# A change to a kernel

A Trainium2 kernel in raw Bass. Each change is traced through the code before it is run; then its result is given, and at the end why.

## The inputs

From the reference program:

~~~python
D_MODEL = 1024
BATCH = 1
SEQ = 1024
DEPTH = 1
N_META = 16
GRID_W = 64
BRANCH_W = D_MODEL // 2
D_MIX = 3 * BRANCH_W
NORM_EPS = 1e-6
NA_HD = 64
NA_HEADS = BRANCH_W // NA_HD
WIN_R = 8
WIN_C = 16
GLA_HEADS = 4
GLA_DV = BRANCH_W // GLA_HEADS
GLA_DK = GLA_DV // 2
GLA_KW = GLA_HEADS * GLA_DK
GLA_LR = 16
GLA_NORMALIZER = 16.0
GLA_CHUNK = 64
GLA_NORM_EPS = 1e-5
RW_N = 64
RW_HEADS = BRANCH_W // RW_N
RW_W_LORA = 64
RW_A_LORA = 64
RW_V_LORA = 32
RW_GN_EPS = 64e-5
CONV_W = 3
NA_COLS = 4 * BRANCH_W
GLA_COLS = 2 * GLA_KW + 2 * BRANCH_W + 2 * GLA_LR
RW_SHIFT_COLS = 3 * BRANCH_W + 2 * RW_W_LORA + 2 * RW_A_LORA
RW_COLS = RW_SHIFT_COLS + BRANCH_W
P_IN = NA_COLS + GLA_COLS + RW_COLS
_first_inputs = first_inputs
_narrow_inputs = first_inputs
DEPTH_2 = 2
N_MIXERS = 2
HEAD_DIM = 64
N_Q_HEADS = D_MODEL // HEAD_DIM
N_KV_HEADS = N_Q_HEADS // 4
GQA_GROUP = N_Q_HEADS // N_KV_HEADS
WINDOW = 128
BLOCK = 128
ROT_DIM = HEAD_DIM // 4
ROPE_THETA = 500000.0
def setup_inputs(seed=0):
    out = dict(first_inputs(seed))
    for name, value in second_inputs(seed + 1).items():
        if name != "x":
            out[name + "_2"] = value
    return out
def setup_inputs(seed=0):
    import zlib
    import numpy as np
    out = dict(_drawn_inputs(seed))
    spreads = {}
    factors = {'attn_sink_2': 64.0, 'lru_b_rgate_2': 55.421, 'lru_b_igate_2': 33.595}
    for name, (base, spread) in spreads.items():
        noise = np.random.default_rng([zlib.crc32(name.encode()), seed]).standard_normal(out[name].shape)
        drawn = base * np.exp(spread * noise) if base else spread * noise
        out[name] = __import__('jax').numpy.asarray(drawn.astype(out[name].dtype))
    for name, factor in factors.items():
        out[name] = (out[name] * factor).astype(out[name].dtype)
    return out
~~~

## The kernel

This version passes the check below. Parts that the changes do not touch are left out, as marked.

~~~python
from contextlib import ExitStack, contextmanager
import numpy as np
import concourse.bass as bass
from concourse import mybir
F32 = mybir.dt.float32
I32 = mybir.dt.int32
U32 = mybir.dt.uint32
ALU = mybir.AluOpType
ACT = mybir.ActivationFunctionType
AX = mybir.AxisListType
P = 128
D = 1024
KD = D // P
# ... lines 14 to 19 left out
NT = SEQ // P
NC = SEQ // CH
# ... lines 22 to 28 left out
WIN_R, WIN_C = 8, 16
RPB_R, RPB_C = 2 * WIN_R - 1, 2 * WIN_C - 1
# ... lines 31 to 36 left out
NE, FF, CAP = 16, 1024, 128
HALF_FF = FF // 2
SLABS = 24
# ... lines 40 to 42 left out
        self.sem, self.n = sem, 0
    def up(self, by=1):
        self.n += by
        return self.sem, by
    def now(self):
        return self.sem, self.n
# ... lines 49 to 59 left out
    def sb(self, name, shape, dt=F32):
        return self.own(name, shape, dt)
    def sem(self, name):
        t = Tally(self.ctx.enter_context(self.nc.semaphore(f"{name}_{self.number}")))
        self.tallies.append(t)
        return t
# ... lines 66 to 68 left out
        for first in [n for n in numbers if n - 1 not in numbers]:
# ... lines 70 to 79 left out
        st = Stage(k, sb, ctx)
# ... lines 81 to 83 left out
    gp, done = k.nc.gpsimd, k.constants_done
# ... lines 85 to 92 left out
        gp.affine_select(out=ap, in_=ap, compare_op=ALU.is_ge, fill=0.0, base=base, pattern=[[col, cols]],
                         channel_multiplier=part).then_inc(*done.up())
# ... lines 95 to 109 left out
def block_one_norm(k, c, ps, io, hnT, sb):
    nc = k.nc
    with stage(k, sb) as st:
        gcol = st.sb("norm_g_cols", [P, KD])
        xt, dump, stat = ([st.sb(f"{n}{u}", [P, w]) for u in range(4)]
                          for n, w in (("x_tile", D), ("squares", D), ("norm_stats", 2)))
        x_in = [st.sem(f"x_in{u}") for u in range(4)]
        g_in, zeroed = st.sem("norm_g_in"), st.sem("hnT_zeroed")
# ... lines 118 to 131 left out
        def scalar(ac):
            for k in range(n + 1):
                if k < n:
                    u, r = k % 4, rows[k]
                    ac.wait_ge(x_in[u].sem, 16 * (k // 4 + 1))
                    ac.activation(dump[u][0:r, :], xt[u][0:r, :], ACT.Square,
                                  accum_out=stat[u][0:r, 0:1]).then_inc(*squared.up())
# ... lines 139 to 181 left out
def project(pe, ps, w, src, spans, banks, out_rows=P):
# ... lines 183 to 195 left out
def attention_branch(k, c, ps, io, hnT, mix, sb):
    nc = k.nc
    with stage(k, sb) as st:
        NP, NR, RING = BW // P, SEQ // CH, 4
# ... lines 200 to 204 left out
        bias = st.sb("na_bias", [P, NP * RPB_R, CH])
        away, edge = st.sb("na_outside", [P, CH]), st.sb("na_edge", [P, 2, CH])
        s_sb, pT, stat = ([st.sb(f"na_{name}{u}", shape) for u in range(3)] for name, shape in (
            ("scores", [P, 512 + META]), ("probs_T", [P, 5, P]), ("stats", [P, 6])))
# ... lines 209 to 212 left out
        projected, copied, sig, gated = st.sem("projected"), st.sem("copied"), st.sem("gate_sigmoid"), st.sem("gated")
        vturned, vcopied = st.sem("v_turned"), st.sem("v_copied")
        scored, chain, maxed, exped, inverted, spread = (st.sem(name) for name in (
# ... lines 216 to 256 left out
        def window(r):
            first = min(max(r - WIN_R // 2, 0), NC - WIN_R)
# ... lines 259 to 333 left out
        def scores_tensor(pe, i):
            (a, b), p, r = lane(i), i // NR, i % NR
            first = X0 + CH * window(r)[0]
# ... lines 337 to 351 left out
        def values_tensor(pe, i):
            (_, b), u, p, r = lane(i), i % 3, i // NR, i % NR
            first = window(r)[0]
# ... lines 355 to 416 left out
        def scalar(ac):
# ... lines 418 to 428 left out
            for i in range(n + 2):
# ... lines 430 to 434 left out
                if i < n:
# ... lines 436 to 438 left out
                    ac.activation(s_sb[u][:, :], s_sb[u][:, :], ACT.Exp, bias=stat[u][:, 2:3],
                                  accum_out=stat[u][:, 3:4]).then_inc(*exped.up())
# ... lines 441 to 521 left out
def gla_branch(k, c, ps, io, hnT, mix, sb):
    nc = k.nc
    with stage(k, sb) as st:
# ... lines 525 to 528 left out
        gd, up = st.sb("gla_gd", [48, COLS]), st.sb("gla_up", [48, 2 * P])
# ... lines 530 to 535 left out
        S = [st.sb(f"gla_state{d}", [P, NC + 2, P]) for d in range(2)]
# ... lines 537 to 541 left out
        lowered, logged, logsig, zeroed, summed = (st.sem(n) for n in (
# ... lines 543 to 546 left out
        read, o_copied, squared, rooted, sig, gated, scaled, normed = (st.sem(n) for n in (
# ... lines 548 to 563 left out
        def claim(pe, *name):
            u = number[name]
            before = sum(reads(units[x]) for x in range(u % 3, u, 3))
# ... lines 567 to 575 left out
        def tokens(ch):
# ... lines 577 to 907 left out
        def decay_vector(ve, p, j):
            n, first = len(chunks_of(j)), chunks_of(j)[0]
# ... lines 910 to 1006 left out
def rwkv_branch(k, c, ps, io, hnT, mix, sb):
    nc = k.nc
    with stage(k, sb) as st:
# ... lines 1010 to 1021 left out
        S, eps = st.sb("rw_state", [P, 2, CH]), st.sb("rw_eps", [P, 1])
# ... lines 1023 to 1029 left out
        projected, copied, mixed_in, ranked, lora, tanhed = (st.sem(n) for n in (
# ... lines 1031 to 1035 left out
        mixed_k, bonus_in, bonused, bonus_out, sig, gated = (st.sem(n) for n in (
# ... lines 1037 to 1518 left out
        def lora_scalar(ac, p):
            bank, (sig0, _, sig1, _) = Lane(GROUPS * p).bank, temps(p)[0]
            for i in range(12):
# ... lines 1522 to 1524 left out
                bias = (w0, a0)[which][:, d, p:p + 1]
                if which == 0:
                    ac.activation((sig0, sig1)[d][:, col:col + n], bank[i % 3][:, 0:n], ACT.Sigmoid, bias=bias).then_inc(*lora.up())
                elif j == 0:
                    ac.activation(KB[d][:, 0, slot_b(d)][:, M0:], bank[i % 3][:, 0:META], ACT.Sigmoid,
                                  bias=bias).then_inc(*alpha_meta.up())
                    ac.activation(KB[d][:, 1:1 + (n - META) // CH, slot_b(d)], by_chunk(bank[i % 3][:, META:n]), ACT.Sigmoid,
                                  bias=bias).then_inc(*lora.up())
                else:
                    ac.activation(KB[d][:, col // CH:(col + n) // CH, slot_b(d)], by_chunk(bank[i % 3][:, 0:n]), ACT.Sigmoid,
                                  bias=bias).then_inc(*lora.up())
# ... lines 1536 to 1933 left out
def out_products(pe, ps, blocks, wt, xt, src_in, w_in, used, taken):
    for t in range(NT):
# ... lines 1936 to 1945 left out
        m.then_inc(*used.up())
def block_one_out(k, ps, io, mix, X, sb):
    nc = k.nc
    with stage(k, sb) as st:
# ... lines 1950 to 1954 left out
        stat = st.sb("out_stats", [P, 2])
        src_in, w_in = [st.sem(f"mix_in{i}") for i in range(4)], [st.sem(f"out_w_in{i}") for i in range(6)]
        g_in, h_in, used, taken = st.sem("final_g_in"), [st.sem(f"h_in{i}") for i in range(4)], st.sem("multiplied"), st.sem("added")
# ... lines 1958 to 1966 left out
        def vector(ve):
            ve.wait_ge(g_in.sem, 16)
            for t in range(NT):
                ve.wait_ge(used.sem, t + 1)
# ... lines 1971 to 1982 left out
                ve.scalar_tensor_tensor(X[:, t, :], y[:, :], stat[:, 1:2], g[:, :], ALU.mult, ALU.mult).then_inc(*scaled.up())
        def scalar(ac):
            for t in range(NT):
# ... lines 1986 to 1988 left out
                ac.activation(dump[:, :], y[:, :], ACT.Square, accum_out=stat[:, 0:1]).then_inc(*squared.up())
# ... lines 1990 to 1997 left out
def transpose_x(nc, c, ps, X, xT, st):
    turned, even, odd = st.sem("x_turned"), st.sem("x_even_copied"), st.sem("x_odd_copied")
# ... lines 2000 to 2013 left out
    def scalar(ac):
        for i in range(0, 2 * NT, 2):
            ac.wait_ge(turned.sem, i + 1)
            ac.activation(*part(i), ACT.Copy).then_inc(*even.up())
# ... lines 2018 to 2024 left out
def windowed_attention(k, c, ps, io, X, mix, sb):
    nc = k.nc
    with stage(k, sb) as st:
# ... lines 2028 to 2039 left out
        s_sb, pT, stat = ([st.sb(f"a_{n}{u}", shape) for u in range(3)] for n, shape in (
            ("s", [P, 2, 3 * P + 1]), ("pT", [P, 2, 3 * P]), ("st", [P, 8])))
# ... lines 2042 to 2047 left out
        sunk, scored, chain, maxed, exped, inverted, spread = (st.sem(n) for n in (
# ... lines 2049 to 2133 left out
        def qkv_scalar(ac):
            for m in range(20):
# ... lines 2136 to 2140 left out
                ac.activation(raw[:, h:h + 512], ps[m % 4][:, :], ACT.Copy).then_inc(*raw_copied.up())
                if m == 3:
                    for t in range(NT):
                        ac.wait_ge(vmade.sem, t + 1)
                        ac.activation(vt[:, t, :], ps[6 + t % 2][:, 0:256], ACT.Copy).then_inc(*vtaken.up())
# ... lines 2146 to 2158 left out
        def tensor(pe):
            pe.wait_ge(rotated.sem, 20)
            pe.wait_ge(vtaken.sem, NT)
            for i in range(STEPS):
# ... lines 2163 to 2184 left out
                if 2 <= i < n + 2:
                    u, qb, pair = items[i - 2]
                    for h in range(2):
                        pe.wait_ge(spread.sem, 2 * (i - 2) + h + 1)
                        for z in range(len(blocks_of(qb))):
                            x = pe.transpose(ps[2 * u + h][:, z * P:(z + 1) * P], s_sb[u][:, h, z * P:(z + 1) * P],
                                             c["ident"][:, :])
                        x.then_inc(*p_turned.up())
                if i < n:
# ... lines 2194 to 2196 left out
                    for h, half in enumerate(HALF):
# ... lines 2198 to 2200 left out
        def scalar(ac):
            ac.preload_act_table_set("natural_log_exp_and_others")
            ac.wait_ge(g.sem, g.n)
            for i in range(STEPS):
                if 3 <= i < n + 3:
                    u, qb, pair = items[i - 3]
                    ac.wait_ge(pv.sem, i - 2)
                    ac.activation(oT[:, pair, qb * P:(qb + 1) * P], ps[2 * u][:, 3 * P:], ACT.Copy).then_inc(*o_taken.up())
                if 1 <= i < n + 1:
# ... lines 2210 to 2213 left out
                    for h in range(2):
                        ac.activation(s_sb[u][:, h, 0:w], s_sb[u][:, h, 0:w], ACT.Exp, bias=stat[u][:, 2 + h:3 + h],
                                      accum_out=stat[u][:, 4 + h:5 + h]).then_inc(*exped.up())
                if 2 <= i < n + 2:
                    u, qb, pair = items[i - 2]
                    for h in range(2):
                        ac.wait_ge(p_turned.sem, 2 * (i - 2) + h + 1)
                        ac.activation(pT[u][:, h, 0:width(qb)], ps[2 * u + h][:, 0:width(qb)],
                                      ACT.Copy).then_inc(*p_copied.up())
                t = norm_step(i, 1)
                if t is not None:
# ... lines 2225 to 2227 left out
                    ac.activation(y[(t + 1) % 2][:, :], y[t % 2][:, :], ACT.Square, bias=lst[:, 3:4],
                                  accum_out=lst[:, 4:5]).then_inc(*squared.up())
                    ac.wait_ge(*squared.now())
                    ac.activation(lst[:, 4:5], lst[:, 4:5], ACT.Ln, bias=lst[:, 7:8], scale=1.0 / D).then_inc(*l_chain.up())
                    ac.wait_ge(*l_chain.now())
                    ac.activation(lst[:, 5:6], lst[:, 4:5], ACT.Exp, scale=-0.5).then_inc(*rooted.up())
                t = norm_step(i, 3)
                if t is not None:
                    ac.wait_ge(shifted.sem, t + 1)
                    ac.activation(y[t % 2][:, :], y[t % 2][:, :], ACT.Identity, bias=lst[:, 6:7],
                                  scale=lst[:, 5:6]).then_inc(*normed.up())
        def vector(ve):
            ve.wait_ge(g.sem, g.n)
            ve.wait_ge(rotated.sem, 20)
            for i in range(STEPS):
                if 1 <= i < n + 1:
# ... lines 2244 to 2247 left out
                    for h in range(2):
                        w = width(items[i - 1][1])
                        ve.tensor_scalar(s_sb[u][:, h, 0:w], s_sb[u][:, h, 0:w], stat[u][:, 6 + h:7 + h], None,
                                         ALU.mult).then_inc(*spread.up())
# ... lines 2252 to 2262 left out
                if out_step(i) and out_step(i)[2] == 6:
                    t, half, _ = out_step(i)
                    s = slice(512 * half, 512 * half + 512)
# ... lines 2266 to 2270 left out
                    ve.scalar_tensor_tensor(y[t % 2][:, s], X[:, t, s], ALPHA, ps[6 + half][:, :], ALU.mult, ALU.add,
                                            accum_out=lst[:, half:half + 1]).then_inc(*out_taken.up())
# ... lines 2273 to 2288 left out
        def gpsimd(gp):
            def set_sink(i):
                u, qb, pair = items[i]
                head = 8 * (pair // 4) + pair % 4
                gp.tensor_copy(s_sb[u][:, :, width(qb):width(qb) + 1],
                               sink[:, head:head + 5:4].unsqueeze(2)).then_inc(*sunk.up())
# ... lines 2295 to 2297 left out
            for i in range(STEPS):
# ... lines 2299 to 2303 left out
                if t is not None:
# ... lines 2305 to 2307 left out
                    gp.tensor_tensor(X[:, t, :], y[t % 2][:, :], ln_b[:, :], ALU.add).then_inc(*stored.up())
        setup_gpsimd(nc.gpsimd)
        setup_sync(nc.sync)
        transpose_x(nc, c, ps, X, xT, st)
# ... lines 2312 to 2318 left out
def lru(k, c, ps, io, X, mix, sb):
    nc = k.nc
    with stage(k, sb) as st:
# ... lines 2322 to 2336 left out
        small_in, zeroed, series, grown = st.sem("l_small_in"), st.sem("l_zeroed"), st.sem("l_series"), st.sem("l_series_exp")
        w_in, wg_in, wo_in, ln_in = [st.sem(f"l_w_in{i}") for i in range(3)], st.sem("l_wg_in"), st.sem("l_wo_in"), st.sem("ln_in")
        projected, raw_copied, convolved, gated_in, gates = (st.sem(n) for n in (
            "projected", "raw_copied", "convolved", "gates_in", "gates"))
        logged, scaled_in, decayed, tanhed, moved, united, rooted, first, scanned = (st.sem(n) for n in (
            "logged", "scaled_in", "decayed", "tanhed", "moved", "united", "rooted", "first", "scanned"))
# ... lines 2343 to 2354 left out
        def setup_gpsimd(gp):
            gp.memset(raw[:, :, :], 0.0).then_inc(*zeroed.up())
            gp.wait_ge(*zeroed.now())
            gp.memset(eps[:, :], LN_EPS).then_inc(*zeroed.up())
        def setup_scalar(ac):
            ac.wait_ge(series.sem, 1)
            ac.activation(sm[0][:, :, :], sm[0][:, :, :], ACT.Exp).then_inc(*grown.up())
            ac.wait_ge(zeroed.sem, 2)
# ... lines 2363 to 2388 left out
        def sync(sp):
# ... lines 2390 to 2395 left out
            def gate_weights(n):
                if n:
                    sp.wait_ge(gated_in.sem, 16 * n)
                for q, name in enumerate(("lru_w_rgate_2", "lru_w_igate_2")):
# ... lines 2400 to 2417 left out
        def tensor(pe):
            def blocks(n, kind):
                for x in range(2):
# ... lines 2421 to 2424 left out
                    if kind == 0 and n >= 2 and x == 0:
                        pe.wait_ge(gates.sem, 16 * (n - 1))
# ... lines 2427 to 2430 left out
            def gate_products(n):
# ... lines 2432 to 2434 left out
                for u, (x, z) in enumerate(lanes):
                    for q in range(2):
                        for j, (col, w) in enumerate(HALVES):
                            s = 2 * (2 * u + q) + j
                            if s >= 4:
                                pe.wait_ge(gates.sem, 16 * n + s - 3)
# ... lines 2441 to 2452 left out
            pe.wait_ge(gates.sem, 64)
# ... lines 2454 to 2471 left out
        def scalar(ac):
            def copy_raw(n):
                for x in range(2):
                    if n:
                        ac.wait_ge(convolved.sem, 8 * (n - 1) + 4 * (x + 1))
                    for j, (col, w) in enumerate(HALVES):
                        ac.wait_ge(projected.sem, 8 * n + 2 * x + j + 1)
                        ac.activation(raw[:, x, 2 + col:2 + col + w], ps[2 * x + j][:, :], ACT.Copy).then_inc(*raw_copied.up())
            def gelu_square(n):
                for x in range(2):
                    for j, (col, w) in enumerate(HALVES):
                        ac.wait_ge(projected.sem, 8 * n + 4 + 2 * x + j + 1)
                        ac.activation(gT[:, 2 * n + x, col:col + w], ps[4 + 2 * x + j][:, :], ACT.Square).then_inc(*gsq.up())
            def gelu_sigmoid(n):
                for x in range(2):
                    for j, (col, w) in enumerate(HALVES):
                        s = slice(col, col + w)
# ... lines 2489 to 2491 left out
            def gate_sigmoids(n):
                for u, (x, z) in enumerate(lanes):
# ... lines 2494 to 2496 left out
                    for q, dst in enumerate((rr, ii)):
                        for j, (col, w) in enumerate(HALVES):
                            s = 2 * (2 * u + q) + j
                            ac.wait_ge(gated_in.sem, 16 * n + s + 1)
                            ac.activation(dst[u][:, col:col + w], ps[s % 4][:, :], ACT.Sigmoid,
                                          bias=bg[:, q, z, 2 * n + x:2 * n + x + 1]).then_inc(*gates.up())
            def decays(n):
                for u in range(4):
                    ac.wait_ge(logged.sem, 4 * n + u + 1)
                    ac.activation(aa[u][:, :], rr[u][:, :], ACT.Exp).then_inc(*decayed.up())
# ... lines 2507 to 2530 left out
            for i in range(NT + 1):
                if i < NT:
                    s = lst[i % 2]
                    ac.wait_ge(meaned.sem, i + 1)
                    ac.activation(sq[:, :], y[i % 2], ACT.Square, bias=s[:, 3:4], accum_out=s[:, 4:5]).then_inc(*squared.up())
                    ac.wait_ge(*squared.now())
                    ac.activation(s[:, 4:5], s[:, 4:5], ACT.Ln, bias=eps[:, :], scale=1.0 / D).then_inc(*l_chain.up())
                    ac.wait_ge(*l_chain.now())
                    ac.activation(s[:, 5:6], s[:, 4:5], ACT.Exp, scale=-0.5).then_inc(*rstd.up())
                if i >= 1:
                    s = lst[(i - 1) % 2]
                    ac.wait_ge(shifted.sem, i)
                    ac.activation(y[(i - 1) % 2], y[(i - 1) % 2], ACT.Identity, bias=s[:, 6:7],
                                  scale=s[:, 5:6]).then_inc(*normed.up())
        def vector(ve):
# ... lines 2546 to 2557 left out
            def gelu_poly(n):
                for x in range(2):
                    for j, (col, w) in enumerate(HALVES):
# ... lines 2561 to 2565 left out
            def gelu_end(n):
                for x in range(2):
                    for j, (col, w) in enumerate(HALVES):
# ... lines 2569 to 2574 left out
            for n in range(N):
                for u, (x, z) in enumerate(lanes):
                    ve.wait_ge(gates.sem, 16 * n + 4 * (u + 1))
# ... lines 2578 to 2589 left out
                for u, (x, z) in enumerate(lanes):
                    at = 0 if z == 0 else SEQ - 1
                    back = slice(0, SEQ) if z == 0 else slice(SEQ - 1, None, -1)
                    ve.wait_ge(rooted.sem, 4 * n + u + 1)
                    ve.memset(rr[u][:, at:at + 1], 1.0).then_inc(*first.up())
                    ve.wait_ge(*first.now())
                    ve.wait_ge(scaled_in.sem, 4 * n + u + 1)
                    ve.tensor_tensor(ii[u][:, :], rr[u][:, :], ii[u][:, :], ALU.mult).then_inc(*first.up())
                    ve.wait_ge(*first.now())
# ... lines 2599 to 2605 left out
            for i in range(NT + 2):
                if i < NT:
# ... lines 2608 to 2611 left out
                    for h in range(2):
                        cols = slice(512 * h, 512 * h + 512)
                        ve.scalar_tensor_tensor(y[i % 2][:, cols], X[:, i, cols], ALPHA, ps[2 * (i % 4) + h][:, :], ALU.mult,
                                                ALU.add, accum_out=s[:, h:h + 1]).then_inc(*out_taken.up())
# ... lines 2616 to 2627 left out
        def gpsimd(gp):
            for n in range(N):
                for x in range(2):
                    gp.wait_ge(scanned.sem, 4 * n + 2 * x + 2)
                    gp.tensor_tensor(rr[2 * x][:, :], rr[2 * x][:, :], rr[2 * x + 1][:, :], ALU.add).then_inc(*merged.up())
            gp.wait_ge(ln_in.sem, 32)
            for t in range(NT):
                gp.wait_ge(scaled.sem, t + 1)
                gp.tensor_tensor(X[:, t, :], y[t % 2], ln_b, ALU.add).then_inc(*stored.up())
        setup_sync(nc.sync)
        setup_gpsimd(nc.gpsimd)
        transpose_x(nc, c, ps, X, xT, st)
        setup_scalar(nc.scalar)
        setup_vector(nc.vector)
        sync(nc.sync)
        gpsimd(nc.gpsimd)
        tensor(nc.tensor)
        scalar(nc.scalar)
        vector(nc.vector)
def moe(k, c, ps, io, layer, X, rows, out, sb):
    nc = k.nc
# ... lines 2649 to 2666 stand in the diff
            "used", "sigmoid", "acted", "h_turned", "h_even", "h_odd", "y_even", "y_odd"))
        ln_in, y_in = st.sem("ln_in"), [st.sem(f"y_in{t}") for t in range(NT)]
        total, mean, squared, varied, rooted, flipped, shifted, normed, scaled, stored, out_done = (st.sem(n) for n in (
            "total", "mean", "squared", "varied", "rooted", "flipped", "shifted", "normed", "scaled", "stored", "out_done"))
        def slab(e, i):
            if i < 16:
                h, d = i // 8, i % 8
                w = io["moe_w_gate_up_2"][layer][e][d * P:(d + 1) * P, :]
                return w.rearrange("p (x c) -> p x c", x=2)[:, :, h * HALF_FF:(h + 1) * HALF_FF]
            w = io["moe_w_down_2"][layer][e][(i - 16) * P:(i - 15) * P, :]
            return w.rearrange("p (x c) -> p x c", x=2)
        def sync(sp):
            sp.dma_start(wr[:, :, :], io["moe_w_router_2"][layer].rearrange("(k p) e -> p k e",
                                                                           p=P)).then_inc(*router_in.up(16))
            for e in range(NE):
                for i in range(SLABS):
# ... lines 2683 to 2701 stand in the diff
                    pe.wait_ge(odd.sem, k)
                    for d in range(KD):
# ... lines 2704 to 2716 stand in the diff
                for b in range(KD):
                    m = pe.transpose(ps[4 + b // 4][:, (b % 4) * P:(b % 4) * P + P], xg[:, b * P:(b + 1) * P],
                                     c["ident"][:, :])
                m.then_inc(*x_turned.up())
            def turn_hidden(e, h):
                pe.wait_ge(acted.sem, 4 * e + 2 * h + 2)
                for b in range(4 * h, 4 * h + 4):
                    m = pe.transpose(ps[4 + b // 2 % 2][:, (2 * h + b % 2) * P:(2 * h + b % 2) * P + P],
                                     hid[:, b * P:(b + 1) * P], c["ident"][:, :])
                m.then_inc(*h_turned.up())
            def multiply(e, i, lhsT, banks):
                pe.wait_ge(landed[i].sem, 16 * (e + 1))
                for j in range(2):
# ... lines 2730 to 2735 stand in the diff
                pe.wait_ge(x_odd.sem, e + 1)
                for d in range(KD):
                    multiply(e, d, xs, ps[0:2])
# ... lines 2739 to 2776 stand in the diff
                    ac.wait_ge(used.sem, SLABS * e + 8 * (h + 1))
                    ac.activation(hid[:, HALF_FF * h:HALF_FF * h + HALF_FF], ps[2 * h][:, :],
                                  ACT.Sigmoid).then_inc(*sig.up())
                    ac.wait_ge(h_turned.sem, 2 * e + h + 1)
                    ac.activation(hs[:, 512 * h:512 * h + 256], ps[4][:, 256 * h:256 * h + 256],
                                  ACT.Copy).then_inc(*h_even.up())
                if e < NE - 1:
                    copy_tokens(e + 1)
# ... lines 2785 to 2800 stand in the diff
                    ve.tensor_scalar(stat[u][:, 1:2], stat[u][:, 0:1], -1.0, None, ALU.mult).then_inc(*maxed.up())
# ... lines 2802 to 2856 stand in the diff
                if e:
                    gp.wait_ge(scattered.sem, 16 * e)
                gp.indirect_dma_start(y_rows[:, :], bass.IndirectOffsetOnAxis(ap=tokens[:, e:e + 1], axis=0), ys[:, :],
                                      None, compute_op=ALU.add).then_inc(*scattered.up(16))
            gp.wait_ge(scattered.sem, 16 * NE)
        row = lambda i: ring[:, i, :, :].rearrange("p x c -> p (x c)")
        g, b = xs, hs
        def norm_sync(sp):
            sp.dma_start(g[:, :], io["ln_ffn_g_2"][layer].partition_broadcast(P)).then_inc(*ln_in.up(16))
            sp.dma_start(b[:, :], io["ln_ffn_b_2"][layer].partition_broadcast(P)).then_inc(*ln_in.up(16))
            for t in range(NT):
                sp.dma_start(row(t), y_rows[t * P:(t + 1) * P, :]).then_inc(*y_in[t].up(16))
            if out is not None:
                for t in range(NT):
                    sp.wait_ge(stored.sem, t + 1)
                    sp.dma_start(out[0, t * P:(t + 1) * P, :], X[:, t, :]).then_inc(*out_done.up(16))
                sp.wait_ge(out_done.sem, 16 * NT)
        def norm_vector(ve):
            ve.wait_ge(ln_in.sem, 32)
            for k in range(NT + 3):
                if k < NT:
                    s = stat[k]
                    ve.wait_ge(y_in[k].sem, 16)
                    ve.scalar_tensor_tensor(row(NT + k), X[:, k, :], ALPHA - 1.0, row(k), ALU.mult, ALU.add,
                                            accum_out=s[:, 3:4]).then_inc(*total.up())
# ... lines 2882 to 2897 left out
        def norm_scalar(ac):
            for k in range(NT + 2):
                if k < NT:
                    s = stat[k]
                    ac.wait_ge(mean.sem, k + 1)
                    ac.activation(row(2 * NT + k), row(NT + k), ACT.Square, bias=s[:, 0:1],
                                  accum_out=s[:, 1:2]).then_inc(*squared.up())
# ... lines 2905 to 2908 left out
                if k >= 2:
                    s = stat[k - 2]
                    ac.wait_ge(shifted.sem, k - 1)
                    ac.activation(row(NT + k - 2), row(NT + k - 2), ACT.Identity, bias=s[:, 0:1],
                                  scale=s[:, 2:3]).then_inc(*normed.up())
        def norm_gpsimd(gp):
            gp.wait_ge(ln_in.sem, 32)
            for t in range(NT):
                gp.wait_ge(scaled.sem, t + 1)
                gp.tensor_tensor(X[:, t, :], row(NT + t), b[:, :], ALU.add).then_inc(*stored.up())
# ... lines 2919 to 2943 left out
def program(nc, io, out, mix, rows):
    with ExitStack() as ctx:
        k = Core(nc, ctx)
        ps = [ctx.enter_context(nc.psum_tensor(f"bank{i}", [P, 512], F32)) for i in range(8)]
# ... lines 2948 to 2958 left out
        with phase(nc, k) as own:
            X = own("X", [P, NT, D], F32)
            for stage in (
                lambda sb: block_one_out(k, ps, io, mix, X, sb),
                lambda sb: windowed_attention(k, c, ps, io, X, mix, sb),
                lambda sb: mixer_out(k, ps, io, mix, 8, io["attn_w_o_2"][0], 0, X, sb),
                lambda sb: moe(k, c, ps, io, 0, X, rows, None, sb),
                lambda sb: lru(k, c, ps, io, X, mix, sb),
                lambda sb: mixer_out(k, ps, io, mix, 8, io["lru_w_out_2"][0], 1, X, sb),
                lambda sb: moe(k, c, ps, io, 1, X, rows, out, sb),
# ... lines 2969 to 2971 left out
def rope_tables():
# ... lines 2973 to 2975 left out
    cos, sin, turn = np.ones((P, SEQ), np.float32), np.zeros((P, SEQ), np.float32), np.zeros((P, P), np.float32)
# ... lines 2977 to 3004 left out
~~~

## The check

Each version is built for the chip and then run in the instruction-level simulator with its race detector on. The run must end, and the outputs must be finite and agree with the reference within bounds. A version can fail by a data race, a semaphore race, a deadlock, NaN or inf, wrong values, a read of memory that it has not written, or a refusal by the build. The simulator fills memory that was never written with NaN and refuses most reads of bytes that still belong to an earlier tile.

## Change 1, to the kernel above

~~~diff
--- before.py
+++ after.py
@@ -2649,18 +2649,26 @@
     with stage(k, sb) as st:
         x_rows, y_rows = rows
         ring = st.sb("ring", [P, SLABS, 2, HALF_FF])
-        spare = [st.sb(f"m_spare{i}", [P, KD, P]) for i in range(4)]
+        spare = [st.sb(f"m_spare{i}", [P, KD, P]) for i in range(3)]
         xg, xs, hs = st.sb("m_picked", [P, D]), st.sb("m_picked_T", [P, D]), st.sb("m_hidden_T", [P, FF])
         hid, ys, wr = st.sb("m_hidden", [P, FF]), st.sb("m_ys", [P, D]), st.sb("m_router", [P, KD, NE])
         affT, top = st.sb("m_aff", [NE, SEQ]), st.sb("m_top", [NE, CAP])
         at, atf = st.sb("m_top_at", [NE, CAP], U32), st.sb("m_top_at_float", [NE, CAP])
         gates, tokens = st.sb("m_gates", [P, NE]), st.sb("m_tokens", [P, NE], I32)
-        stat, aff = [st.sb(f"m_st{i}", [P, 6]) for i in range(NT)], [st.sb(f"m_aff_tile{i}", [P, NE]) for i in range(4)]
+        stat, aff = [st.sb(f"m_st{i}", [P, 6]) for i in range(NT)], st.sb("m_aff_tiles", [P, NT, NE + 1])
+        SLOTS, FAST = 4 + NT, 2
+        places, counts = st.sb("m_places", [P, P]), [st.sb(f"m_counts{x}", [P, NT, SLOTS]) for x in range(FAST)]
+        rank, junk, chosen = st.sb("m_rank", [P, FAST, NT]), [st.sb(f"m_junk{i}", [P, 512]) for i in range(4)], st.sb("m_chosen", [P, NT, P])
         landed = [st.sem(f"slab_landed{i}") for i in range(SLABS)]
         router_in, rows_out = st.sem("router_in"), st.sem("rows_out")
         turned, even, odd, logits, maxed, exped, inverted, affed, aff_turned, aff_taken = (st.sem(n) for n in (
             "turned", "even_copied", "odd_copied", "logits", "maxed", "exped", "inverted", "affed", "aff_turned", "aff_taken"))
         topped, top_turned, picked = st.sem("topped"), st.sem("top_turned"), st.sem("picked")
+        zeroed, numbered, placed, places_in = (st.sem(n) for n in ("zeroed", "numbered", "places", "places_in"))
+        spread, ranked, marked, listed = ([st.sem(f"{n}{x}") for x in range(FAST)] for n in (
+            "spread", "ranked", "marked", "listed"))
+        counted, counts_to = st.sem("counted"), [sum((t > 0) + (t > 4) + 2 + t for t in range(n)) for n in range(NT + 1)]
+        COUNTS = (counts_to[NT], counts_to[NT] + 36)
         gathered, scattered = k.swaps[layer]
         x_turned, x_even, x_odd = (st.sem(n) for n in ("x_turned", "x_even", "x_odd"))
         used, sig, acted, h_turned, h_even, h_odd, y_even, y_odd = (st.sem(n) for n in (
@@ -2683,19 +2691,29 @@
                     if e:
                         sp.wait_ge(used.sem, SLABS * (e - 1) + i + 1)
                     sp.dma_start(ring[:, i, :, :], slab(e, i)).then_inc(*landed[i].up(16))
+        def spread_bank(x, t):
+            return ps[(6, 2)[x] + t // 4][:, t % 4 * P:t % 4 * P + P]
+        def spread_tensor(pe, x, t):
+            pe.transpose(spread_bank(x, t), aff[:, t, x:x + 1].broadcast_to([P, P]), c["ident"][:, :]).then_inc(*spread[x].up())
+        def list_tensor(pe, x, bank):
+            for t in range(NT):
+                pe.wait_ge(marked[x].sem, t + 1)
+                m = pe.matmul(bank[:, 0:NE + 1], chosen[:, t, :], aff[:, t, :], start=t == 0, stop=t == NT - 1)
+            m.then_inc(*listed[x].up())
         def tensor(pe):
+            pe.matmul(ps[7][:, 0:P], c["ones"][:, :], c["before"][:, :]).then_inc(*placed.up())
             for k in range(NT + 2):
                 if k < NT:
-                    u = k % 4
-                    if k >= 4:
-                        pe.wait_ge(aff_taken.sem, k - 3)
+                    u = k % 3
+                    if k >= 3:
+                        pe.wait_ge(aff_taken.sem, k - 2)
                     for b in range(KD):
                         m = pe.transpose(ps[2 * u + b // 4][:, (b % 4) * P:(b % 4) * P + P], X[:, k, b * P:(b + 1) * P],
                                          c["ident"][:, :])
                         if b % 4 == 3:
                             m.then_inc(*turned.up())
                 if 1 <= k <= NT:
-                    u = (k - 1) % 4
+                    u = (k - 1) % 3
                     if k == 1:
                         pe.wait_ge(router_in.sem, 16)
                     pe.wait_ge(even.sem, k)
@@ -2704,13 +2722,18 @@
                         m = pe.matmul(ps[2 * u][:, 0:NE], spare[u][:, d, :], wr[:, d, :], start=d == 0, stop=d == KD - 1)
                     m.then_inc(*logits.up())
                 if k >= 2:
-                    u = (k - 2) % 4
+                    u = (k - 2) % 3
                     pe.wait_ge(affed.sem, k - 1)
-                    pe.transpose(ps[2 * u + 1][0:NE, 0:P], aff[u][:, :], c["ident"][:, :]).then_inc(*aff_turned.up())
+                    if k == 2:
+                        pe.wait_ge(places_in.sem, 1)
+                    else:
+                        pe.wait_ge(counted.sem, counts_to[k - 2])
+                    spread_tensor(pe, 0, k - 2)
+                    pe.transpose(ps[2 * u + 1][0:NE, 0:P], aff[:, k - 2, 0:NE], c["ident"][:, :]).then_inc(*aff_turned.up())
             pe.wait_ge(aff_taken.sem, NT)
-            pe.wait_ge(topped.sem, 3 * CAP // 8 + 1)
-            pe.transpose(ps[4][:, 0:NE], atf[:, :], c["ident"][0:NE, 0:NE])
-            pe.transpose(ps[4][:, NE:2 * NE], top[:, :], c["ident"][0:NE, 0:NE]).then_inc(*top_turned.up())
+            for t in range(NT):
+                spread_tensor(pe, 1, t)
+            list_tensor(pe, 0, ps[4])
             pe.wait_ge(picked.sem, 2)
             def turn_tokens(e):
                 pe.wait_ge(gathered.sem, 16 * (e + 1))
@@ -2730,6 +2753,10 @@
                     m = pe.matmul(banks[j][:, :], lhsT[:, (i % 8) * P:(i % 8 + 1) * P], ring[:, i, j, :], start=i % 8 == 0,
                                   stop=i % 8 == KD - 1)
                 m.then_inc(*used.up())
+            def turn_top():
+                pe.wait_ge(topped.sem, 3 * CAP // 8)
+                pe.transpose(ps[2][:, 0:NE], atf[:, :], c["ident"][0:NE, 0:NE])
+                pe.transpose(ps[2][:, NE:2 * NE], top[:, :], c["ident"][0:NE, 0:NE]).then_inc(*top_turned.up())
             turn_tokens(0)
             for e in range(NE):
                 pe.wait_ge(x_even.sem, e + 1)
@@ -2739,38 +2766,52 @@
                 for d in range(KD):
                     if d == 5:
                         turn_hidden(e, 0)
+                    if e == 0 and d == 0:
+                        pe.wait_ge(counted.sem, COUNTS[1])
+                    if e == 0 and d == 4:
+                        list_tensor(pe, 1, ps[7])
                     multiply(e, 8 + d, xs, ps[2:4])
                 pe.wait_ge(h_even.sem, 2 * e + 1)
                 pe.wait_ge(h_odd.sem, 2 * e + 1)
                 if e:
                     pe.wait_ge(y_even.sem, e)
                     pe.wait_ge(y_odd.sem, e)
+                else:
+                    pe.wait_ge(ranked[0].sem, 1)
+                    pe.wait_ge(picked.sem, 4)
                 for d in range(KD):
                     if d == 3:
                         turn_hidden(e, 1)
                     if d == 4:
                         pe.wait_ge(h_even.sem, 2 * e + 2)
                         pe.wait_ge(h_odd.sem, 2 * e + 2)
-                    if d == 6 and e < NE - 1:
+                    if d == 6 and e < NE - 1 and e != FAST - 1:
                         turn_tokens(e + 1)
                     multiply(e, 16 + d, hs, ps[6:8])
+                if e == FAST - 1:
+                    turn_top()
+                    turn_tokens(e + 1)
         def scalar(ac):
             for dst in rows:
                 ac.dma_start(dst.rearrange("(t p) d -> p t d", p=P), X[:, :, :]).then_inc(*rows_out.up(16))
+            ac.wait_ge(placed.sem, 1)
+            ac.activation(places[:, :], ps[7][:, 0:P], ACT.Copy).then_inc(*places_in.up())
             for k in range(NT + 1):
                 if k < NT:
-                    u = k % 4
+                    u = k % 3
                     ac.wait_ge(turned.sem, 2 * k + 1)
                     ac.activation(spare[u][:, 0:4, :], ps[2 * u][:, :].rearrange("p (b t) -> p b t", b=4),
                                   ACT.Copy).then_inc(*even.up())
                 if k >= 1:
-                    u = (k - 1) % 4
+                    u = (k - 1) % 3
                     ac.wait_ge(maxed.sem, 2 * k)
-                    ac.activation(aff[u][:, :], ps[2 * u][:, 0:NE], ACT.Exp, bias=stat[u][:, 1:2],
+                    ac.activation(aff[:, k - 1, 0:NE], ps[2 * u][:, 0:NE], ACT.Exp, bias=stat[u][:, 1:2],
                                   accum_out=stat[u][:, 2:3]).then_inc(*exped.up())
             def copy_tokens(e):
                 ac.wait_ge(x_turned.sem, e + 1)
                 ac.activation(xs[:, 0:512], ps[4][:, :], ACT.Copy).then_inc(*x_even.up())
+                if e == 0:
+                    ac.activation(xs[:, 512:1024], ps[5][:, :], ACT.Copy).then_inc(*x_odd.up())
             copy_tokens(0)
             for e in range(NE):
                 for h in range(2):
@@ -2785,16 +2826,55 @@
                 ac.wait_ge(used.sem, SLABS * (e + 1))
                 if e:
                     ac.wait_ge(scattered.sem, 16 * e)
+                ac.wait_ge(picked.sem, 2 * min(e + 1, FAST + 1))
                 ac.activation(ys[:, 0:512], ps[6][:, :], ACT.Copy, scale=gates[:, e:e + 1]).then_inc(*y_even.up())
+        def count_vector(ve, x, t, first, last, op, weight, slot):
+            n = last - first
+            if counted.n >= 4:
+                ve.wait_ge(counted.sem, counted.n - 3)
+            ve.scalar_tensor_tensor(junk[counted.n % 4][:, 0:n * P].rearrange("p (k j) -> p k j", j=P),
+                                    ps[(6, 2)[x] + first // 4][:, first % 4 * P:first % 4 * P + n * P].rearrange(
+                                        "p (k j) -> p k j", j=P), aff[:, t, x:x + 1],
+                                    weight[:, :].unsqueeze(1).broadcast_to([P, n, P]), op, ALU.mult,
+                                    accum_out=counts[x][:, t, slot:slot + 1]).then_inc(*counted.up())
+        def count_own_vector(ve, x, t):
+            count_vector(ve, x, t, t, t + 1, ALU.is_gt, c["ones"], 2)
+            count_vector(ve, x, t, t, t + 1, ALU.is_equal, c["after"], 3)
+        def count_before_vector(ve, x, t):
+            for i, (first, last) in enumerate(((0, min(t, 4)), (4, t))):
+                if first < last:
+                    count_vector(ve, x, t, first, last, ALU.is_ge, c["ones"], i)
+        def count_behind_vector(ve, x, t):
+            for i, (first, last) in enumerate(((t + 1, 4), (max(t + 1, 4), NT))):
+                if first < last:
+                    count_vector(ve, x, t, first, last, ALU.is_gt, c["ones"], 4 + i)
+        def choose_vector(ve, x):
+            ve.wait_ge(counted.sem, COUNTS[x])
+            ve.tensor_reduce(rank[:, x, :], counts[x][:, :, :], AX.X, ALU.add).then_inc(*ranked[x].up())
+            ve.wait_ge(*ranked[x].now())
+            ve.wait_ge(places_in.sem, 1)
+            for t in range(NT):
+                if x:
+                    ve.wait_ge(listed[x - 1].sem, 1)
+                ve.tensor_scalar(chosen[:, t, :], places[:, :], rank[:, x, t:t + 1], None, ALU.is_equal).then_inc(*marked[x].up())
+        def pick_vector(ve, x, bank):
+            ve.wait_ge(listed[x].sem, 1)
+            ve.tensor_scalar(tokens[:, x:x + 1], bank[:, NE:NE + 1], 0.25, None, ALU.add).then_inc(*picked.up())
+            ve.tensor_copy(gates[:, x:x + 1], bank[:, x:x + 1]).then_inc(*picked.up())
         def vector(ve):
+            ve.tensor_reduce(aff[:, 0, NE:], c["after"][:, :], AX.X, ALU.add).then_inc(*numbered.up())
+            ve.wait_ge(*numbered.now())
+            for t in range(1, NT):
+                ve.tensor_scalar(aff[:, t, NE:], aff[:, 0, NE:], float(P * t), None, ALU.add).then_inc(*numbered.up())
+            ve.wait_ge(zeroed.sem, FAST)
             for k in range(NT + 2):
                 if k < NT:
-                    u = k % 4
+                    u = k % 3
                     ve.wait_ge(turned.sem, 2 * k + 2)
                     ve.tensor_copy(spare[u][:, 4:8, :],
                                    ps[2 * u + 1][:, :].rearrange("p (b t) -> p b t", b=4)).then_inc(*odd.up())
                 if 1 <= k <= NT:
-                    u = (k - 1) % 4
+                    u = (k - 1) % 3
                     ve.wait_ge(logits.sem, k)
                     ve.tensor_reduce(stat[u][:, 0:1], ps[2 * u][:, 0:NE], AX.X, ALU.max).then_inc(*maxed.up())
                     ve.wait_ge(*maxed.now())
@@ -2802,55 +2882,102 @@
                     ve.wait_ge(exped.sem, k)
                     ve.reciprocal(stat[u][:, 3:4], stat[u][:, 2:3]).then_inc(*inverted.up())
                     ve.wait_ge(*inverted.now())
-                    ve.tensor_scalar(aff[u][:, :], aff[u][:, :], stat[u][:, 3:4], None, ALU.mult).then_inc(*affed.up())
+                    ve.tensor_scalar(aff[:, k - 1, 0:NE], aff[:, k - 1, 0:NE], stat[u][:, 3:4], None, ALU.mult).then_inc(*affed.up())
                 if k >= 2:
-                    ve.wait_ge(aff_turned.sem, k - 1)
-                    ve.tensor_copy(affT[:, (k - 2) * P:(k - 1) * P],
-                                   ps[2 * ((k - 2) % 4) + 1][0:NE, 0:P]).then_inc(*aff_taken.up())
-            ve.wait_ge(*aff_taken.now())
-            for i in range(0, CAP, 8):
-                s = slice(i, i + 8)
-                if i:
-                    ve.wait_ge(*topped.now())
+                    t = k - 2
+                    ve.wait_ge(aff_turned.sem, t + 1)
+                    ve.tensor_copy(affT[:, t * P:t * P + P], ps[2 * (t % 3) + 1][0:NE, 0:P]).then_inc(*aff_taken.up())
+                    ve.wait_ge(spread[0].sem, t + 1)
+                    count_before_vector(ve, 0, t)
+                    count_own_vector(ve, 0, t)
+                    for i in range(t):
+                        count_vector(ve, 0, i, t, t + 1, ALU.is_gt, c["ones"], 4 + t)
+            choose_vector(ve, 0)
+            pick_vector(ve, 0, ps[4])
+            ve.wait_ge(spread[1].sem, NT)
+            for t in range(NT):
+                count_before_vector(ve, 1, t)
+                count_own_vector(ve, 1, t)
+                count_behind_vector(ve, 1, t)
+            choose_vector(ve, 1)
+            def round_of_eight(i):
+                s = slice(8 * i, 8 * i + 8)
+                ve.wait_ge(*(topped if i else aff_taken).now())
                 ve.max(top[:, s], affT[:, :]).then_inc(*topped.up())
                 ve.wait_ge(*topped.now())
                 ve.max_index(at[:, s], top[:, s], affT[:, :]).then_inc(*topped.up())
-                ve.match_replace(affT[:, :], top[:, s], affT[:, :], -1.0).then_inc(*topped.up())
+                if i < CAP // 8 - 1:
+                    ve.match_replace(affT[:, :], top[:, s], affT[:, :], -1.0).then_inc(*topped.up())
+            def rounds(first, last):
+                for i in range(first, last):
+                    round_of_eight(i)
+            def copy_tokens(e):
+                ve.wait_ge(x_turned.sem, e + 1)
+                ve.tensor_copy(xs[:, 512:1024], ps[5][:, :]).then_inc(*x_odd.up())
+            def act(e, h):
+                s = slice(HALF_FF * h, HALF_FF * h + HALF_FF)
+                ve.wait_ge(sig.sem, 2 * e + h + 1)
+                ve.tensor_tensor(hid[:, s], hid[:, s], ps[2 * h][:, :], ALU.mult).then_inc(*acted.up())
+                ve.wait_ge(*acted.now())
+                ve.tensor_tensor(hid[:, s], hid[:, s], ps[2 * h + 1][:, :], ALU.mult).then_inc(*acted.up())
+            def copy_hidden(e, h):
+                ve.wait_ge(h_turned.sem, 2 * e + h + 1)
+                ve.tensor_copy(hs[:, 512 * h + 256:512 * h + 512], ps[5][:, 256 * h:256 * h + 256]).then_inc(*h_odd.up())
+            def scale_out(e):
+                ve.wait_ge(used.sem, SLABS * (e + 1))
+                if e:
+                    ve.wait_ge(scattered.sem, 16 * e)
+                ve.wait_ge(picked.sem, 2 * min(e + 1, FAST + 1))
+                ve.tensor_scalar(ys[:, 512:], ps[7][:, :], gates[:, e:e + 1], None, ALU.mult).then_inc(*y_odd.up())
+            rounds(0, 2)
+            act(0, 0)
+            rounds(2, 3)
+            pick_vector(ve, 1, ps[7])
+            copy_hidden(0, 0)
+            rounds(3, 4)
+            act(0, 1)
+            rounds(4, 5)
+            copy_hidden(0, 1)
+            rounds(5, 6)
+            copy_tokens(1)
+            rounds(6, 8)
+            scale_out(0)
+            rounds(8, 10)
+            act(1, 0)
+            rounds(10, 12)
+            copy_hidden(1, 0)
+            rounds(12, 13)
+            act(1, 1)
+            rounds(13, 14)
+            copy_hidden(1, 1)
+            rounds(14, 16)
             ve.wait_ge(*topped.now())
             ve.tensor_copy(atf[:, :], at[:, :]).then_inc(*topped.up())
             ve.wait_ge(top_turned.sem, 1)
-            ve.tensor_copy(tokens[:, :], ps[4][:, 0:NE]).then_inc(*picked.up())
-            ve.tensor_copy(gates[:, :], ps[4][:, NE:2 * NE]).then_inc(*picked.up())
-            def copy_tokens(e):
-                ve.wait_ge(x_turned.sem, e + 1)
-                ve.tensor_copy(xs[:, 512:1024], ps[5][:, :]).then_inc(*x_odd.up())
-            copy_tokens(0)
-            ve.wait_ge(picked.sem, 2)
-            for e in range(NE):
+            ve.tensor_copy(tokens[:, FAST:], ps[2][:, FAST:NE]).then_inc(*picked.up())
+            ve.tensor_copy(gates[:, FAST:], ps[2][:, NE + FAST:2 * NE]).then_inc(*picked.up())
+            copy_tokens(2)
+            scale_out(1)
+            for e in range(FAST, NE):
                 for h in range(2):
-                    s = slice(HALF_FF * h, HALF_FF * h + HALF_FF)
-                    ve.wait_ge(sig.sem, 2 * e + h + 1)
-                    ve.tensor_tensor(hid[:, s], hid[:, s], ps[2 * h][:, :], ALU.mult).then_inc(*acted.up())
-                    ve.wait_ge(*acted.now())
-                    ve.tensor_tensor(hid[:, s], hid[:, s], ps[2 * h + 1][:, :], ALU.mult).then_inc(*acted.up())
-                    ve.wait_ge(h_turned.sem, 2 * e + h + 1)
-                    ve.tensor_copy(hs[:, 512 * h + 256:512 * h + 512], ps[5][:, 256 * h:256 * h + 256]).then_inc(*h_odd.up())
+                    act(e, h)
+                    copy_hidden(e, h)
                 if e < NE - 1:
                     copy_tokens(e + 1)
-                ve.wait_ge(used.sem, SLABS * (e + 1))
-                if e:
-                    ve.wait_ge(scattered.sem, 16 * e)
-                ve.tensor_scalar(ys[:, 512:], ps[7][:, :], gates[:, e:e + 1], None, ALU.mult).then_inc(*y_odd.up())
+                scale_out(e)
         def gpsimd(gp):
             def gather(e):
                 gp.indirect_dma_start(xg[:, :], None, x_rows[:, :], bass.IndirectOffsetOnAxis(
                     ap=tokens[:, e:e + 1], axis=0)).then_inc(*gathered.up(16))
+            for x in range(FAST):
+                gp.memset(counts[x][:, :, :], 0.0).then_inc(*zeroed.up())
             gp.wait_ge(rows_out.sem, 32)
             gp.wait_ge(picked.sem, 2)
             gather(0)
             for e in range(NE):
                 if e < NE - 1:
                     gp.wait_ge(x_turned.sem, e + 1)
+                    gp.wait_ge(picked.sem, 2 * min(e + 2, FAST + 1))
                     gather(e + 1)
                 gp.wait_ge(y_even.sem, e + 1)
                 gp.wait_ge(y_odd.sem, e + 1)
~~~

### Trace

1. Hunks, in order.
   - Allocation: `spare` goes from 4 to 3. `aff` becomes one tile [P, 8, 17]. `places`, `counts` (2 × [P, 8, 12]), `rank`, four `junk`, `chosen` and 13 semaphores are new.
   - Tensor, router: a `places` product goes to bank 7, `u = k % 3`, and a spread per tile goes to banks 6/7.
   - Tensor, after the router: spreads for expert 1 go to banks 2/3, and lists go to bank 4 and later bank 7. `turn_top` moves to bank 2 after expert 1.
   - Scalar: copies `places`, exps into the new `aff`, and copies both halves of `xs` for expert 0.
   - Vector: numbering, counts, choosing, and the max rounds interleaved with experts 0 and 1.
   - GpSimd: two memsets and new `picked` waits.

2. Space. Ring 98304, spare 12288, five 4 KiB tiles 20480, junk 8192, affT 4096, chosen 4096, the rest about 4.2 KiB: near 151.7 KB per partition. X adds 32768, about 184.5 KB. Some 28 KB remain for the constants under the 208 KiB of the Trainium skill's SBUF page, and growth is under 10 KB. The size of the constants is not printed, but they are [P, P]-like. No fault appears.

3. Three-way rotation on the tensor engine. Tile k uses banks 2u, 2u+1 with u = k%3, after `aff_taken >= k - 2`, i.e. tile k−3 taken. k=3 waits for 1, k=7 for 5. Taking tile k−3 comes after its exp, its logits and its transpose, so the banks, `spare[u]` and `stat[u]` are all free. Banks 6 and 7 lie outside the rotation.

4. Can `places` and the spreads meet in bank 7? `pe.matmul(ps[7][:, 0:P], ones, before)` is read by ACT, which raises `places_in`. The first spread (k=2) waits for that, and bank 7 is spread into only from t=4. Ordered.

5. Does the spread of tile t hit the bank while VectorE reads it? PE waits `counted >= counts_to[t]`. Tile t issues (t>0)+(t>4) counts before, 2 own, and t of the earlier tiles against it: the summand exactly. counts_to[1]=2, counts_to[2]=2+4=6, counts_to[8]=7+3+16+28=54. So PE writes only after every count of earlier tiles.

6. Can that wait deadlock? PE step k=t+2 needs the counts of tile t−1, done in VectorE iteration t+1. That iteration needs `turned`, `logits`, `aff_turned`, `spread` and `exped` of step t+1, all supplied by PE step t+1 or by ACT after it. VectorE iteration t+2 then needs `turned`, `logits` and `spread` of PE step t+2; the first two are issued before the `affed` wait. The order advances.

7. Count arithmetic. The transpose of a broadcast column gives bank[q, j] = aff[j]. Counts are: earlier tiles `is_ge`, own tile `is_gt` plus `is_equal` times `after`, later tiles `is_gt`. That is a stable descending rank, with ties to the lower index, if `after` marks j < p. The same assumption makes its row sum the token number p, so the two uses agree. The definitions of `before` and `after` stand in lines left out.

8. Slots. x=0 uses 0,1 / 2,3 / 4+t up to 11, and SLOTS is 12. x=1 uses 0..5. Unwritten slots are read by `tensor_reduce`: who writes them? `gp.memset(counts[x]...)`, awaited by `ve.wait_ge(zeroed.sem, FAST)`. Counts for x=1: before 10, own 16, behind 3+7=10, so 36; COUNTS[1]=90. It matches.

9. `junk[n % 4]` reuse: count n waits for n−3 increments, so count n−4 has finished. Widths reach four tiles = 512, and the splits at 4 keep each read in one bank. One PSUM input, one SBUF input and a pointer scalar obey the PSUM page's rule of at most one tensor input from PSUM.

10. Expert 1's spreads go to banks 2 and 3 after `aff_taken >= 8`. Tile 7 (u=1) used them last and is taken by then. `list_tensor(pe, 0, ps[4])` uses bank 4, whose last tile was 5. `marked[0]` follows `counted >= 54` and `ranked`. PE reads `aff[:, t, 0:17]`; column 16 was written by VectorE well before `marked`, on that FIFO queue.

11. `chosen` overwritten for x=1 while PE still reads it? `ve.wait_ge(listed[x - 1].sem, 1)` closes that. PE takes `picked >= 2` before `turn_tokens(0)` writes bank 4, so `pick_vector(0)` has read it. Adding 0.25 makes the integer conversion safe under truncation or rounding.

12. Expert 0 on PE. The first half of the gate and up products uses banks 0/1. At d=0 of the second half `counted >= 90` frees 2/3. At d=4 `list_tensor(1, ps[7])` waits `marked[1] >= 8`, which needs only counts and `listed[0]`. The open groups sit in banks 2/3, so a start in bank 7 clears none of their bits.
   VectorE then runs rounds 0-1, `act(0, 0)` (sig 1 after used 8), round 2, and `pick_vector(1)`, which waits for the list PE issues before `turn_hidden(0)` at d=5. That turn needs `acted` 2, already given by `act(0, 0)`. No cycle.

13. Down products of expert 0 write banks 6 and 7. `ranked[0] >= 1` closes the reads of bank 6, and `picked >= 4` closes the read of the list in bank 7. At d=3 `acted` 4 comes from `act(0, 1)`; at d=4 `h_odd` 2 comes from `copy_hidden(0, 1)`. At d=6 `turn_tokens(1)` needs gather(1): `x_turned` 1 and `picked` 4, both available.

14. `x_odd` now has two incrementing engines. Can a wrong one meet PE's wait for 1? VectorE's first comes after `x_turned >= 2`, which PE issues after it has passed that wait. So ACT's increment is alone there.

15. Expert 1. VectorE finishes rounds 8 to 15 around `act` and `copy_hidden`. Total `topped`: 15×3+2=47, plus the `atf` copy = 48 = `3 * CAP // 8`. `turn_top` waits for 48. Its bank 2 was last read under `acted` 8, awaited in `turn_hidden(1, 1)`.
   Then VectorE picks (6), GpSimd gathers 2 on `x_turned` 2 and `picked` 6, and PE's `turn_tokens(2)` passes on that gather. So bank 2 is not rewritten before its copies finish.

16. Does `scale_out(1)` placed after `copy_tokens(2)` block gather(2)? GpSimd issues gather(2) before it waits `y_odd` 2, and PE needs `y` of expert 1 only in expert 2. It does not. `xg` is free by `x_turned` 2.

17. Gates and tokens: scale e waits `picked` 2, 4, 6; columns 0, 1 and 2.. are written separately. Rounds on `affT` wait `aff_taken` 8 first and then the latest `topped`, so the in-place replacement precedes the next maximum.

18. Weighing: no count, bank or wait disagrees. What remains open is the unseen form of `before`, `after` and `ones`, and the exactness of the transposed values in the comparisons. The riskiest new access is the down product into bank 7 after the list of expert 1, closed by `pe.wait_ge(picked.sem, 4)`. The forecast is a pass.

Verdict before the run: it passes the check (chance of passing: 82 in 100).

### Result

The version passed the check. It also gave the right result on a Trainium2 chip.

## Why change 1 passed

A near version failed with a data race:

~~~text
RaceCondition: Single-core race (core 0)
WRITE(m_junk_10) without proper synchronization with prior op WRITE(m_junk_10) which is DVE instruction #2187, but this WRITE is only synchronized with DVE instructions through #2184.
[cut]
~~~

From that version to this one (the hunks that bear on the fault; 2 others are left out):

~~~diff
--- before.py
+++ after.py
@@ -2659,5 +2659,5 @@
         SLOTS, FAST = 4 + NT, 2
         places, counts = st.sb("m_places", [P, P]), [st.sb(f"m_counts{x}", [P, NT, SLOTS]) for x in range(FAST)]
-        rank, junk, chosen = st.sb("m_rank", [P, FAST, NT]), st.sb("m_junk", [P, 512]), st.sb("m_chosen", [P, NT, P])
+        rank, junk, chosen = st.sb("m_rank", [P, FAST, NT]), [st.sb(f"m_junk{i}", [P, 512]) for i in range(4)], st.sb("m_chosen", [P, NT, P])
         landed = [st.sem(f"slab_landed{i}") for i in range(SLABS)]
         router_in, rows_out = st.sem("router_in"), st.sem("rows_out")
@@ -2666,6 +2666,8 @@
         topped, top_turned, picked = st.sem("topped"), st.sem("top_turned"), st.sem("picked")
         zeroed, numbered, placed, places_in = (st.sem(n) for n in ("zeroed", "numbered", "places", "places_in"))
-        spread, counted, ranked, marked, listed = ([st.sem(f"{n}{x}") for x in range(FAST)] for n in (
-            "spread", "counted", "ranked", "marked", "listed"))
+        spread, ranked, marked, listed = ([st.sem(f"{n}{x}") for x in range(FAST)] for n in (
+            "spread", "ranked", "marked", "listed"))
+        counted, counts_to = st.sem("counted"), [sum((t > 0) + (t > 4) + 2 + t for t in range(n)) for n in range(NT + 1)]
+        COUNTS = (counts_to[NT], counts_to[NT] + 36)
         gathered, scattered = k.swaps[layer]
         x_turned, x_even, x_odd = (st.sem(n) for n in ("x_turned", "x_even", "x_odd"))
@@ -2725,4 +2727,6 @@
                     if k == 2:
                         pe.wait_ge(places_in.sem, 1)
+                    else:
+                        pe.wait_ge(counted.sem, counts_to[k - 2])
                     spread_tensor(pe, 0, k - 2)
                     pe.transpose(ps[2 * u + 1][0:NE, 0:P], aff[:, k - 2, 0:NE], c["ident"][:, :]).then_inc(*aff_turned.up())
@@ -2825,25 +2829,26 @@
                 ac.wait_ge(picked.sem, 2 * min(e + 1, FAST + 1))
                 ac.activation(ys[:, 0:512], ps[6][:, :], ACT.Copy, scale=gates[:, e:e + 1]).then_inc(*y_even.up())
-        def count_vector(ve, x, t, first, last, op, slot):
+        def count_vector(ve, x, t, first, last, op, weight, slot):
             n = last - first
-            ve.scalar_tensor_tensor(junk[:, 0:n * P].rearrange("p (k j) -> p k j", j=P),
+            if counted.n >= 4:
+                ve.wait_ge(counted.sem, counted.n - 3)
+            ve.scalar_tensor_tensor(junk[counted.n % 4][:, 0:n * P].rearrange("p (k j) -> p k j", j=P),
                                     ps[(6, 2)[x] + first // 4][:, first % 4 * P:first % 4 * P + n * P].rearrange(
                                         "p (k j) -> p k j", j=P), aff[:, t, x:x + 1],
-                                    c["ones"][:, :].unsqueeze(1).broadcast_to([P, n, P]), op, ALU.mult,
-                                    accum_out=counts[x][:, t, slot:slot + 1]).then_inc(*counted[x].up())
+                                    weight[:, :].unsqueeze(1).broadcast_to([P, n, P]), op, ALU.mult,
+                                    accum_out=counts[x][:, t, slot:slot + 1]).then_inc(*counted.up())
         def count_own_vector(ve, x, t):
-            count_vector(ve, x, t, t, t + 1, ALU.is_gt, 2)
-            ve.scalar_tensor_tensor(junk[:, 0:P], spread_bank(x, t), aff[:, t, x:x + 1], c["after"][:, :], ALU.is_equal,
-                                    ALU.mult, accum_out=counts[x][:, t, 3:4]).then_inc(*counted[x].up())
+            count_vector(ve, x, t, t, t + 1, ALU.is_gt, c["ones"], 2)
+            count_vector(ve, x, t, t, t + 1, ALU.is_equal, c["after"], 3)
         def count_before_vector(ve, x, t):
             for i, (first, last) in enumerate(((0, min(t, 4)), (4, t))):
                 if first < last:
-                    count_vector(ve, x, t, first, last, ALU.is_ge, i)
+                    count_vector(ve, x, t, first, last, ALU.is_ge, c["ones"], i)
         def count_behind_vector(ve, x, t):
             for i, (first, last) in enumerate(((t + 1, 4), (max(t + 1, 4), NT))):
                 if first < last:
-                    count_vector(ve, x, t, first, last, ALU.is_gt, 4 + i)
+                    count_vector(ve, x, t, first, last, ALU.is_gt, c["ones"], 4 + i)
         def choose_vector(ve, x):
-            ve.wait_ge(*counted[x].now())
+            ve.wait_ge(counted.sem, COUNTS[x])
             ve.tensor_reduce(rank[:, x, :], counts[x][:, :, :], AX.X, ALU.add).then_inc(*ranked[x].up())
             ve.wait_ge(*ranked[x].now())
~~~

The easiest place to break is `junk`, the scratch output of `count_vector`. Nothing reads it, yet every count must write its result, up to [P, 512], somewhere. Count n (from 0) uses `junk[counted.n % 4]` after `ve.wait_ge(counted.sem, counted.n - 3)`, so counts 0 to n-4, the last user among them, have finished.

The near version had one `m_junk`, and its counts only incremented `counted[x]`, with no wait between them. Its message names two writes of `m_junk_10`, the earlier being DVE instruction #2187, the later covered only through #2184. The later instruction has no number; in the printed hunks only counts write `junk`. The rule comes from the message: order on one VectorE queue does not by itself order two writes. The rotation keeps up to four counts in flight under one `counted` sequence.

The near version also let the tensor engine spread tile t into bank 6 or 7 with no `counted` wait, while VectorE could still be counting earlier columns of that bank. `pe.wait_ge(counted.sem, counts_to[k - 2])` now closes that; the PSUM page of the Trainium skill forbids two engines in one bank and quadrant at once. No printed run shows that collision.

With `COUNTS` equal to 54 and 90, the reductions and the bank 2/3 hand-over wait for exactly the counts issued.

The trace in hindsight. The forecast was right. Step 9 decided it: the wait for n-3 increments covers count n-4, the previous writer of the same `junk` tile. Step 5 closed the spread into banks 6 and 7. Recounted: 54 and 36 counts, slots to 11, `topped` 47 plus 1, 13 new semaphores, and about 151.7 KB, or 184.5 KB with X. 

Steps 2 and 7 rested on left-out lines: the size of the constants, and the contents of `before`, `after` and `ones`. The pass settles that the space suffices and the constants give a usable rank. The chip run's right result agrees with the exactness step 18 left open, for the tested inputs.

To carry over. When a change adds a series of vector instructions whose full outputs go to a throwaway buffer, check that each reuse of that buffer waits for its previous writer, even on the same engine. Check too that the tensor engine waits for the last count before writing more columns of the bank being read.
